# A change to a kernel

A Trainium2 kernel in raw Bass. Each change is traced through the code before it is run; then its result is given, and at the end why.

## The inputs

From the reference program:

~~~python
D_MODEL = 1024
BATCH = 1
SEQ = 512
DEPTH = 2
NORM_EPS = 1e-6
D_FF = 2816
D_MIX = D_MODEL
MLA_HEADS = 8
MLA_NOPE_DIM = 64
MLA_ROPE_DIM = 32
MLA_V_DIM = 64
MLA_QK_DIM = MLA_NOPE_DIM + MLA_ROPE_DIM
MLA_Q_RANK = 256
MLA_KV_RANK = 128
MLA_WIDTH = MLA_HEADS * MLA_V_DIM
ROPE_THETA = 10000.0
Q_BLOCK = 128
CONV_WIDTH = D_MIX // 4
CONV_KERNEL = 31
HY_WIDTH = D_MIX - MLA_WIDTH - CONV_WIDTH
HY_ORDER = 2
HY_SHORT_KERNEL = 3
HY_EMB_DIM = 33
HY_FILTER_DIM = 64
HY_FAST_DECAY_PCT = 0.3
HY_SLOW_DECAY_PCT = 1.5
HY_DECAY_TARGET = 1e-2
HY_FILTER_OUT = HY_ORDER * 2 * HY_WIDTH
IN_MLA_Q = MLA_Q_RANK
IN_MLA_KV = MLA_KV_RANK
IN_MLA_KPE = MLA_ROPE_DIM
IN_CONV = 2 * CONV_WIDTH
IN_HY = (HY_ORDER + 1) * HY_WIDTH
OFF_Q = 0
OFF_KV = OFF_Q + IN_MLA_Q
OFF_KPE = OFF_KV + IN_MLA_KV
OFF_CONV = OFF_KPE + IN_MLA_KPE
OFF_HY = OFF_CONV + IN_CONV
IN_COLS = OFF_HY + IN_HY
DEPTH_2 = 1
MEM_LEN = 256
HEAD_DIM = 64
NSA_HEADS = 16
NSA_KV_GROUPS = 4
CMP_LEN = 32
CMP_STRIDE = 16
def setup_inputs(seed=0):
    out = dict(first_inputs(seed))
    for name, value in second_inputs(seed + 1).items():
        if name != "x":
            out[name + "_2"] = value
    return out
def setup_inputs(seed=0):
    import zlib
    import numpy as np
    out = dict(_drawn_inputs(seed))
    spreads = {}
    factors = {'conv_ln_b': 2.895,
     'hy_filt_freq': 5.54,
     'g_mix_2': 3.128,
     'cmp_pos_k_2': 64.0,
     'cmp_pos_v_2': 64.0,
     'b_rg_a_2': 33.855,
     'b_rg_i_2': 8.0,
     'g_mem_2': 8.0,
     'g_mlp_2': 10.204,
     'g_final_2': 8.065,
     'conv_b_2': 3.632}
    for name, (base, spread) in spreads.items():
        noise = np.random.default_rng([zlib.crc32(name.encode()), seed]).standard_normal(out[name].shape)
        drawn = base * np.exp(spread * noise) if base else spread * noise
        out[name] = __import__('jax').numpy.asarray(drawn.astype(out[name].dtype))
    for name, factor in factors.items():
        out[name] = (out[name] * factor).astype(out[name].dtype)
    return out
~~~

## The kernel

This version passes the check below. Parts that the changes do not touch are left out, as marked.

~~~python
# ... lines 1 to 3 stand in the diff
import concourse.bass as bass
from concourse import mybir
F32 = mybir.dt.float32
F32R = mybir.dt.float32r
I32 = mybir.dt.int32
ALU = mybir.AluOpType
ACT = mybir.ActivationFunctionType
AX = mybir.AxisListType
P = 128
T = 512
TB = T // P
D = 1024
KC = D // P
# ... lines 17 to 21 left out
QK = NOPE + ROPE
# ... lines 23 to 25 left out
HYC = 256
HYF = 64
EMB = 33
MEM = 256
HEADS2, GROUPS = 16, 4
HD = 64
NCMP = (T - 32) // 16 + 1
# ... lines 33 to 38 stand in the diff
MAGIC = 1.5 * 2.0 ** 23
TWO_PI = (6.28125, 1.93500518798828125e-3, 3.0199159819567e-7)
NEG = -1e30
# ... lines 42 to 49 left out
    at, places = 0, {}
# ... lines 51 to 58 left out
def stream():
    first = {8: 0, 10: 0, 12: 0}
    out = []
    def add(k, n):
        out.append((k, first[k], n))
        first[k] += n
    def ffn(parts, per):
        for part in parts:
            add(8, per * part)
            add(part, 8)
    for _ in range(DEPTH):
        ffn(PARTS, 2)
        add(8, 14)
        add(8, 8)
# ... lines 73 to 81 stand in the diff
class Walk:
# ... lines 83 to 85 left out
    def gemm(self):
        self.n += 1
        self.m += 1
        return self.n - 1, self.m - 1
    def small(self):
        self.aux += 1
        self.m += 1
        return self.aux - 1, self.m - 1
# ... lines 94 to 98 left out
def build(nc, d):
    places, ncols = column_places()
    plan, _ = stream()
    ctx = ExitStack()
    with ctx:
# ... lines 104 to 106 left out
        K1 = 1024
        KB2 = T * 4
        X_AT, U_AT, RING_AT = 0, 16 * K1, 48 * K1
        H_AT = 96 * K1
        TMP_AT = 144 * K1
# ... lines 112 to 114 left out
        u_hi = place("u_hi", [P, KC, T], F32R, U_AT)
        u_lo = place("u_lo", [P, KC, T], F32R, U_AT + 16 * K1)
# ... lines 117 to 121 left out
        sq = [place(f"sq{i}", [P, T], F32, TMP_AT + i * KB2) for i in range(2)]
# ... lines 123 to 125 left out
        sg = [place(f"sg{i}", [P, T], F32, TMP_AT + (7 + i) * KB2) for i in range(2)]
        htmp = [place(f"htmp{i}", [P, T], F32, TMP_AT + (9 + i) * KB2) for i in range(2)]
        cosq = place("cosq", [P, T], F32, ROPE_AT)
        sinq = place("sinq", [P, T], F32, ROPE_AT + KB2)
        cols = place("cols", [P, ncols], F32, SMALL_AT)
        at = SMALL_AT + (ncols * 4 + 31) // 32 * 32
        ident = place("ident", [P, P], F32, at)
        ones = place("ones", [P, P], F32, at + 512)
        rot = place("rot", [P, P], F32, at + 1024)
        mx, nb, sums, e0, ri = (place(name, [P, 8, 8], F32, at + 1536 + 256 * k)
                                for k, name in enumerate(("mx", "nb", "sums", "e0", "ri")))
        assert at + 1536 + 5 * 256 <= 175 * K1
        R_AT = 175 * K1
        def mid(name, shape, at, dt=F32):
            return place(name, shape, dt, at)
# ... lines 141 to 173 left out
        pt = [mid(f"pt{i}", [P, 1, TB, P], U_AT + 2 * i * K1) for i in range(4)]
        y2 = mid("y2", [P, KC, T], R_AT)
        gm0 = mid("gm0", [P, KC, T], R_AT + 16 * K1)
# ... lines 177 to 181 left out
        rw = mid("rw", [P, T], H_AT + 29 * K1)
# ... lines 183 to 197 stand in the diff
        v2 = mid("v2", [P, 2, TB, 2, P], H_AT + 32 * K1)
        c_raw = mid("c_raw", [P, 4, T], H_AT + 40 * K1)
        w_c1 = mid("w_c1", [P, 16, 256], U_AT)
        c_dup = mid("c_dup", [P, GROUPS, T], U_AT + 16 * K1)
# ... lines 202 to 210 stand in the diff
        cmask = mid("cmask", [P, TB, CPAD], TMP_AT + 3 * KB2 + 768)
        causal = mid("causal", [P, P], TMP_AT + 3 * KB2 + 1280)
        cos_c = mid("cos_c", [HD, 2, GROUPS * NCMP], TMP_AT + 8 * KB2 + 768)
        out_t = mid("out_t", [P, KC, T], H_AT)
        psum = ctx.enter_context(nc.psum_tensor("psum", [P, 8 * T], F32))
        banks = [psum[:, T * i:T * i + T] for i in range(8)]
        ring = banks[0:4]
        score = [psum[:, T * i:T * i + 2 * T].rearrange("p (b n) -> p b n", b=2) for i in (4, 2)]
# ... lines 219 to 224 stand in the diff
        w_hi_ready = sem("w_hi_ready")
        w_split = sem("w_split")
        gemm_done = sem("gemm_done")
        aux_done = sem("aux_done")
        taken = [sem(f"taken{i}") for i in range(4)]
# ... lines 230 to 241 left out
        vec_ready = sem("vec_ready")
        act_ready = sem("act_ready")
        rope_done = sem("rope_done")
        s_full = sem("s_full")
        s_max = sem("s_max")
        exp_done = sem("exp_done")
        p_norm = sem("p_norm")
        t_full = sem("t_full")
        t_taken = sem("t_taken")
        pv_done = sem("pv_done")
        o_taken = sem("o_taken")
        consts_in = sem("consts_in")
        small_in = sem("small_in")
# ... lines 255 to 257 left out
        act_tick = sem("act_tick")
        out_written = sem("out_written")
        block = ctx.enter_context(nc.Block())
        def col(name, layer, k, rows=P):
            c = places[(name, layer) if layer is not None else name] + k
            return cols[0:rows, c:c + 1]
        def wait_taken(eng, m, i=None):
            eng.wait_ge(taken[m % 4], at_turn(m // 4 + 1, 1, i))
        def weights(n, k):
            hi = w_hi[n % SPLIT][:, 0:k * P].rearrange("p (k n) -> p k n", n=P)
            lo = w_lo[n % SPLIT][:, 0:k * P].rearrange("p (k n) -> p k n", n=P)
            return hi, lo
# ... lines 270 to 272 left out
        def unit(**kw):
            kw["rows"] = slice(0, P) if kw["kind"] == "cmp" else \
                slice(HD * (kw["head"] % 2), HD * (kw["head"] % 2) + HD)
            kw["closes"] = kw["kind"] == "cmp" or kw["head"] % 2 == 1 and kw["i"] == ORDER[-1]
            kw["opens"] = kw["kind"] == "cmp" or kw["head"] % 2 == 0 and kw["i"] == ORDER[0]
            kw["alone"] = kw["kind"] == "cmp"
            kw["chunks"] = [(t, 2 * CPAD) for t in range(TB)] if kw["kind"] == "cmp" else \
                [(c, P) for c in range(kw["n"] // P)]
            return kw
# ... lines 282 to 292 left out
        def nsa_units(compressed):
            out = []
# ... lines 295 to 301 stand in the diff
                                    gate=gates[:, :, 3 * hp:3 * hp + 6]
                                    .rearrange("p t (e k) -> p t e k", k=3)[:, :, :, 0]))
                    continue
                for i in ORDER:
                    n = P * (i + 1)
                    for h in (hp, hp + 1):
                        r = slice(HD * (h % 2), HD * (h % 2) + HD)
                        q = q2[r, h // 2, P * i:P * i + P]
                        out.append(unit(head=h, i=i, kind="pair", scale=HD ** -0.5, n=n, keep=prob2, pt=pt2,
                                        qk=[(b, q, k2[r, b, g, 0:n]) for b in range(2)],
                                        v=[[v2[:, b, j, g // 2, HD * (g % 2):HD * (g % 2) + HD]
                                            for j in range(i + 1)] for b in range(2)],
                                        gate=gates[:, i, 3 * h + 1:3 * h + 3]))
            return out
        def parts_of(units, s):
            return sum(len(u["v"]) for u in units[0:max(s, 0)])
# ... lines 318 to 377 left out
        def _(pe):
            w = Walk()
            def open_bank(m, i=None):
                if i is not None or m >= 4:
                    pe.wait_ge(taken[m % 4], at_turn(m // 4, 1, i))
                return ring[m % 4]
# ... lines 384 to 393 left out
            def of_u(ready=None):
                n, m = w.gemm()
                multiply(n, open_bank(m)[:, :], KC, lambda c: u_hi[:, c, :], lambda c: u_lo[:, c, :],
                         ready=ready)
# ... lines 398 to 442 left out
            def attention(units):
# ... lines 444 to 446 left out
                for s in range(len(units) + VALUES):
# ... lines 448 to 456 left out
                    if 0 <= s - TURN < len(units):
# ... lines 458 to 460 left out
                        for b in range(len(u["v"])):
                            pe.wait_ge(p_norm, p + b + 1)
# ... lines 463 to 474 stand in the diff
                        u, k = units[s - VALUES], u0 + s - VALUES
                        out = product[w.item % 2][u["rows"], :]
                        pe.wait_ge(t_taken, p0 + parts_of(units, s - VALUES + 1))
                        if w.item >= 2:
                            pe.wait_ge(o_taken, w.item - 1)
# ... lines 480 to 482 left out
                    elif s >= VALUES and (s - VALUES) % 2 == 1:
# ... lines 484 to 488 left out
                        for b in range(nb_):
                            for c in range(nc_):
                                last = b == nb_ - 1 and c == nc_ - 1
                                for u, k in both:
# ... lines 493 to 495 left out
                                    if last:
# ... lines 497 to 502 stand in the diff
            def rope_product(raw, rows, cols_, m_raw):
# ... lines 504 to 643 left out
                def project(j, i):
                    ready = u_arrives if i is None and j == 0 else None
                    multiply(w.n + j, open_bank(w.m + j, i)[:, :], KC, lambda c: u_hi[:, c, :],
                             lambda c: u_lo[:, c, :], i, ready, order=(4, 5, 6, 7, 0, 1, 2, 3))
# ... lines 648 to 666 left out
            for t in range(KC):
# ... lines 668 to 672 left out
                for k in range(2):
                    a, m = w.small()
                    pe.matmul(open_bank(m)[:, :], w_ra[:, k, t, :], xc[t % 2][:, :], start=True,
# ... lines 676 to 682 stand in the diff
            for k in range(2):
# ... lines 684 to 686 left out
            for k in range(2):
# ... lines 688 to 691 left out
                for tc in range(2):
                    for c in range(KC):
                        for q, (a_, b_) in enumerate(((mem_hi, hi), (mem_lo, hi), (mem_hi, lo))):
                            mm = pe.matmul(out[:, P * tc:P * tc + P], a_[:, c, P * tc:P * tc + P], b_[:, c, :],
                                           start=(c == 0 and q == 0), stop=(c == KC - 1 and q == 2),
                                           skip_group_check=True)
# ... lines 698 to 718 stand in the diff
                    rope_product(htmp[(k - 1) % 2][:, :], P, T, prev)
# ... lines 720 to 733 left out
            wait_taken(pe, src)
# ... lines 735 to 744 stand in the diff
                hid = []
# ... lines 746 to 764 left out
                else:
# ... lines 766 to 771 left out
                    mm.then_inc(aux_done, 1)
# ... lines 773 to 779 stand in the diff
                multiply(w.n + j, open_bank(w.m + j, i)[:, :], KC, lambda c: u_hi[:, c, :],
# ... lines 781 to 786 left out
        def _(act):
            w = Walk()
            def done(n, i=None):
                act.wait_ge(gemm_done, at_turn(n + 1, 4, i))
            def take(dst, src, m, func=ACT.Copy, **kw):
                return act.activation(dst, src, func, **kw).then_inc(taken[m % 4], 1)
            def small_load(dst, src):
                act.dma_start(dst, src).then_inc(small_in, 16)
                w.loads += 1
# ... lines 796 to 879 left out
            def attention(units):
                u0, p0 = w.unit, w.part
                for s in range(len(units) + TURN):
                    if s < len(units):
                        u, k = units[s], u0 + s
                        n, j = u["n"], k % 8
                        keep, sc = u["keep"][k % 4], score[s % 2]
                        act.wait_ge(s_max, k + 1)
# ... lines 888 to 901 stand in the diff
                    if s >= TURN:
                        u, k = units[s - TURN], u0 + s - TURN
                        p = p0 + parts_of(units, s - TURN)
                        if k >= 4:
                            act.wait_ge(pv_done, k - 3)
                        for b in range(len(u["v"])):
                            act.wait_ge(t_full, p + b + 1)
                            nch, rows = len(u["chunks"]), u["chunks"][0][1]
# ... lines 910 to 915 stand in the diff
            def small_done(a):
                act.wait_ge(aux_done, a + 1)
# ... lines 918 to 1065 left out
            for t in range(KC):
# ... lines 1067 to 1084 left out
                act.activation(th[:, :], rs[:, :], ACT.Tanh, scale=lamt[:, 7, t:t + 1]).then_inc(act_ready, 1)
# ... lines 1086 to 1101 stand in the diff
                take(kx[:, k, :], ring[m % 4][:, 0:MEM], m)
            for k in range(2):
                n, m = w.gemm()
# ... lines 1105 to 1125 stand in the diff
                        act.wait_ge(rope_done, w.rope)
# ... lines 1127 to 1139 left out
            take(sg[0][0:48, :], ring[m % 4][0:48, :], m, ACT.Sigmoid)
# ... lines 1141 to 1164 stand in the diff
                    small_done(a)
# ... lines 1166 to 1172 left out
                else:
                    for e in range(2):
# ... lines 1175 to 1177 left out
                        if e == 0:
                            act.activation(dst, src, ACT.Copy)
# ... lines 1180 to 1186 stand in the diff
            w.split += KC
# ... lines 1188 to 1193 left out
        def _(dve):
            w = Walk()
            links = [0]
            def step(ins):
                links[0] += 1
                ins.then_inc(dve_link, 1)
                return links[0]
            def link(ins):
                dve.wait_ge(dve_link, step(ins))
            def done(n, i=None):
                dve.wait_ge(gemm_done, at_turn(n + 1, 4, i))
            def small_done(a):
                dve.wait_ge(aux_done, a + 1)
            def arrived(ins):
                w.vec += 1
                return ins.then_inc(vec_ready, 1)
# ... lines 1210 to 1366 left out
            def rotate(raw, outs, cos, sin, rows, cols_, m_raw):
# ... lines 1368 to 1379 left out
                for k, (out, r0) in enumerate(outs):
# ... lines 1381 to 1384 left out
                    ins = dve.tensor_tensor(out, a_, b_, ALU.add)
# ... lines 1386 to 1388 left out
            def attention(units, take_tile):
                u0, p0, i0 = w.unit, w.part, w.item
                for s in range(len(units) + VALUES + 1):
                    if s < len(units):
# ... lines 1393 to 1395 left out
                        dve.wait_ge(s_full, k + 1)
                        if u["kind"] == "plain":
# ... lines 1398 to 1411 stand in the diff
                            mask = cmask[:, :, :].unsqueeze(2).broadcast_to([P, TB, 2, CPAD])
                            link(dve.tensor_tensor(each, each, mask, ALU.add))
                            link(dve.tensor_reduce(mx[:, j, :], rows_, AX.X, ALU.max))
# ... lines 1415 to 1421 stand in the diff
                    if 0 <= s - 1 < len(units):
# ... lines 1423 to 1425 left out
                        dve.wait_ge(exp_done, p0 + parts_of(units, s))
                        if u["kind"] == "plain":
# ... lines 1428 to 1443 stand in the diff
                            inv = ri[:, j, :].rearrange("p (t e) -> p t e", e=2)
                            link(dve.tensor_tensor(inv, inv, u["gate"], ALU.mult))
                            dve.tensor_tensor(rows_, rows_,
                                              ri[:, j, :].unsqueeze(2).broadcast_to([P, 2 * TB, CPAD]),
                                              ALU.mult).then_inc(p_norm, 1)
                    if s > VALUES and units[s - VALUES - 1]["closes"]:
                        dve.wait_ge(pv_done, u0 + s - VALUES)
                        if w.item:
# ... lines 1452 to 1457 stand in the diff
                def c(name, k, rows=P):
# ... lines 1459 to 1472 left out
                def convolve(count):
                    for tap in range(taps[0], taps[0] + count):
                        for t in range(2):
# ... lines 1476 to 1481 left out
                            else:
                                ins = dve.scalar_tensor_tensor(acc, src, c("conv_w", TAPS * t + tap), acc,
# ... lines 1484 to 1696 left out
            for t in range(KC):
# ... lines 1698 to 1713 left out
                link(dve.tensor_tensor_scan(rh[:, :], ra[:, :], isg[:, :], 0.0, ALU.mult, ALU.add))
# ... lines 1715 to 1722 stand in the diff
                 lows=[mem_lo[:, k, :] for k in range(KC)], highs=[mem_hi[:, k, :] for k in range(KC)], size=MEM)
# ... lines 1724 to 1744 stand in the diff
                    if item < 4:
# ... lines 1746 to 1750 left out
                prev = this
# ... lines 1752 to 1766 stand in the diff
# ... lines 1767 to 1775 left out
                if side == 0:
                    dve.wait_ge(small_in, 16 * w.loads)
                    flat = GROUPS * NCMP
                    rotate(htmp[0][0:HD, 0:flat],
# ... lines 1780 to 1790 stand in the diff
# ... lines 1791 to 1816 left out
    rot2 = np.zeros((P, P), f)
# ... lines 1818 to 1831 left out
    cc, sc = tables(np.arange(NCMP) * 16 + 31, HD)
    k["cos_c"] = np.stack([np.tile(cc, (1, GROUPS)), np.tile(sc, (1, GROUPS))], 1)
# ... lines 1834 to 1849 left out
    end = np.arange(NCMP) * 16 + 31
    cmask = np.full((T, CPAD), NEG)
# ... lines 1852 to 1859 left out
        gate, up, down = (a[f"{name}_w_{x}"][i] for x in ("gate", "up", "down"))
        first = 0
        for part in PARTS:
# ... lines 1863 to 1889 left out
    first = 0
    for part in PARTS2:
# ... lines 1892 to 1951 left out
~~~

## The check

Each version is built for the chip and then run in the instruction-level simulator with its race detector on. The run must end, and the outputs must be finite and agree with the reference within bounds. A version can fail by a data race, a semaphore race, a deadlock, NaN or inf, wrong values, a read of memory that it has not written, or a refusal by the build. The simulator fills memory that was never written with NaN and refuses most reads of bytes that still belong to an earlier tile.

## Change 1, to the kernel above

~~~diff
--- before.py
+++ after.py
@@ -1,3 +1,4 @@
+import itertools
 import math
 from contextlib import ExitStack
 import numpy as np
@@ -33,6 +34,10 @@
 CPAD = 32
 XHEADS = 4
 PARTS2 = (12, 12, 8)
+BLOCKS2 = (("gm2", 8), ("k", 4), ("q", 8), ("v", 4), ("g", 1), ("c", 4), ("gm0", 8))
+BESIDE = {4 * p + j: b for p in range(8) for j, b in enumerate(
+    ((("q", p + 1),) if p < 7 else (None,)) + (("gm0", p),) +
+    ((("gm2", 2 * p), ("gm2", 2 * p + 1)) if p < 4 else (("c", p - 4), None))) if b is not None}
 RING = 4
 SPLIT = 2
 SLOT = 12 * P
@@ -73,9 +78,13 @@
         ffn(PARTS, 2)
     add(8, 24)
     add(8, 6)
-    add(8, 8)
-    add(8, 21)
-    add(8, 8)
+    at = {}
+    for name, count in BLOCKS2:
+        at[name] = first[8]
+        first[8] += count
+    for name, i in [("k", i) for i in range(4)] + [("q", 0)] + [("v", i) for i in range(4)] + [("g", 0)] + \
+            [BESIDE[s] for s in sorted(BESIDE)]:
+        out.append((8, at[name] + i, 1))
     add(8, 8)
     ffn(PARTS2, 1)
     return out, first
@@ -183,15 +192,16 @@
         ra = mid("ra", [P, T], H_AT + 31 * K1)
         rh = mid("rh", [P, T], H_AT + 35 * K1)
         lamt = mid("lamt", [P, 8, KC], H_AT + 37 * K1)
-        mem_t = mid("mem_t", [P, KC, MEM], R_AT + 20 * K1)
+        mem_t = mid("mem_t", [P, KC, MEM], R_AT + 24 * K1)
         mem_hi = mid("mem_hi", [P, KC, MEM], H_AT + 8 * K1, F32R)
         mem_lo = mid("mem_lo", [P, KC, MEM], H_AT + 16 * K1, F32R)
         kx = mid("kx", [P, 2, MEM], H_AT + 24 * K1)
         vx = mid("vx", [P, 2, MEM], H_AT + 26 * K1)
         qx = mid("qx", [P, 2, T], H_AT + 28 * K1)
-        ox = mid("ox", [P, 2, T], H_AT + 32 * K1)
-        w_xo = mid("w_xo", [P, 2, D], H_AT + 36 * K1)
-        gm2 = [mid(f"gm2{i}", [P, T], H_AT + (44 + 2 * i) * K1) for i in range(2)]
+        ox = mid("ox", [P, 2, T], H_AT + 40 * K1)
+        w_xo = mid("w_xo", [P, 2, D], R_AT + 24 * K1)
+        gm2 = sg[1]
+        ptc = [mid(f"ptc{i}", [P, 1, TB, P], U_AT + 2 * i * K1) for i in range(4)]
         ptx = [mid(f"ptx{i}", [P, 1, TB, P], R_AT + (16 + 2 * i) * K1) for i in range(4)]
         q2 = mid("q2", [P, KC, T], H_AT)
         k2 = mid("k2", [P, 2, GROUPS, T], H_AT + 16 * K1)
@@ -202,9 +212,9 @@
         c_blk = mid("c_blk", [P, 16, GROUPS, NCMP], U_AT + 24 * K1)
         c_hid = mid("c_hid", [P, 2, GROUPS * NCMP], TMP_AT + 7 * KB2)
         w_c2 = mid("w_c2", [P, 2, HD], TMP_AT + 8 * KB2)
-        prob2 = [mid(f"prob2{i}", [P, 2, T], U_AT + 4 * i * K1) for i in range(4)]
-        pt2 = [mid(f"pt2{i}", [P, 2, TB, P], (H_AT + 40 * K1, U_AT + 16 * K1)[i // 2] + 4 * (i % 2) * K1)
-               for i in range(4)]
+        prob2 = [[mid(f"prob2{i}{b}", [P, T], RING_AT + (2 * i + b) * SLOT * 4 + KC * P * 4) for b in range(2)]
+                 for i in range(4)]
+        pt2 = [mid(f"pt2{i}", [P, 2, TB, P], TMP_AT + (4 + 2 * i) * KB2) for i in range(2)]
         k_cmp = mid("k_cmp", [P, GROUPS, 2, CPAD], TMP_AT + 10 * KB2)
         v_cmp = mid("v_cmp", [2 * CPAD, GROUPS, 2, HD], TMP_AT + 2 * KB2)
         gates = mid("gates", [P, TB, 48], TMP_AT + 3 * KB2)
@@ -219,6 +229,8 @@
         product = banks[0:2]
         turned = banks[6:8]
         gg, isg, th = (banks[4], banks[7]), banks[5], banks[6]
+        beside = (banks[0], banks[6])
+        pair_out, pair_turned = banks[1], banks[7]
         def sem(name):
             return ctx.enter_context(nc.semaphore(name))
         w_loaded = [sem(f"w_loaded{i}") for i in range(RING)]
@@ -295,7 +307,8 @@
             for hp in range(0, HEADS2, 2):
                 g = hp // (HEADS2 // GROUPS)
                 if compressed:
-                    out.append(unit(head=hp, i=None, kind="cmp", scale=HD ** -0.5, n=None, keep=prob2, pt=pt2,
+                    out.append(unit(head=hp, i=None, kind="cmp", scale=HD ** -0.5, n=None,
+                                    keep=[k_[0] for k_ in prob2], pt=ptc,
                                     qk=[(i, q2[:, hp // 2, P * i:P * i + P],
                                          k_cmp[:, g, :, :].rearrange("p e n -> p (e n)")) for i in range(TB)],
                                     v=[v_cmp[:, g, :, :].rearrange("p e c -> p (e c)")],
@@ -463,12 +476,7 @@
                             if p + b >= 2:
                                 pe.wait_ge(t_taken, p + b - 1)
                             for c, rows in u["chunks"]:
-                                if u["kind"] == "plain":
-                                    src = keep[:, P * c:P * c + P]
-                                elif u["kind"] == "pair":
-                                    src = keep[:, b, P * c:P * c + P]
-                                else:
-                                    src = keep[:, 0, rows * c:rows * c + rows]
+                                src = keep[:, rows * c:rows * c + rows]
                                 mm = pe.transpose(turned[(p + b) % 2][0:rows, P * c:P * c + P], src, ident[:, :])
                             mm.then_inc(t_full, 1)
                     if s >= VALUES and units[s - VALUES]["alone"]:
@@ -497,6 +505,100 @@
                                         mm.then_inc(pv_done, 1)
                         if both[1][0]["closes"]:
                             w.item += 1
+                w.unit += len(units)
+                w.part += parts_of(units, len(units))
+                pe.wait_ge(o_taken, w.item)
+            def pairs(units):
+                u0, p0 = w.unit, w.part
+                steps = len(units) // 2
+                for m in range(w.m - 4, w.m):
+                    wait_taken(pe, m)
+                def open_beside(m):
+                    wait_taken(pe, m - 2)
+                    return beside[m % 2]
+                raw = None
+                for s in range(steps + 2):
+                    now = [(units[2 * s + e], u0 + 2 * s + e) for e in range(2)] if s < steps else []
+                    last = [(units[2 * s - 2 + e], u0 + 2 * s - 2 + e) for e in range(2)] if 1 <= s <= steps else []
+                    if now:
+                        pe.wait_ge(exp_done, p0 + parts_of(units, 2 * s))
+                        pe.wait_ge(rope_done, w.rope)
+                        for b in range(2):
+                            for e, (u, _) in enumerate(now):
+                                mm = pe.matmul(score[e][:, b, 0:u["n"]], u["qk"][b][1], u["qk"][b][2], start=True,
+                                               stop=True, skip_group_check=True)
+                                if b == 1:
+                                    mm.then_inc(s_full, 1)
+                    chunks = iter(())
+                    m_now = None
+                    if s in BESIDE:
+                        n, m_now = w.gemm()
+                        bank = open_beside(m_now)
+                        pe.wait_ge(w_split, n + 1)
+                        hi, lo = weights(n, KC)
+                        chunks = iter(range(KC))
+                    def project(count):
+                        for c in itertools.islice(chunks, count):
+                            pe.matmul(bank[:, :], hi[:, c, :], u_hi[:, c, :], start=(c == 0), stop=False,
+                                      skip_group_check=True)
+                            pe.matmul(bank[:, :], hi[:, c, :], u_lo[:, c, :], start=False, stop=False,
+                                      skip_group_check=True)
+                            mm = pe.matmul(bank[:, :], lo[:, c, :], u_hi[:, c, :], start=False, stop=(c == KC - 1),
+                                           skip_group_check=True)
+                            if c == KC - 1:
+                                mm.then_inc(gemm_done, 1)
+                    def turn_part(e, b):
+                        u, k = last[e]
+                        p = p0 + parts_of(units, 2 * s - 2 + e) + b
+                        pe.wait_ge(p_norm, p + 1)
+                        pe.wait_ge(t_taken, p)
+                        for c, rows in u["chunks"]:
+                            mm = pe.transpose(pair_turned[:, P * c:P * c + P], u["keep"][k % 4][b][:, P * c:P * c + P],
+                                              ident[:, :])
+                        mm.then_inc(t_full, 1)
+                    project(2)
+                    if last:
+                        turn_part(0, 0)
+                    project(2)
+                    if last:
+                        turn_part(0, 1)
+                    project(1)
+                    if raw is not None:
+                        kind, t, m_raw = raw
+                        a, m = w.small()
+                        out = open_beside(m)
+                        if kind == "q":
+                            wait_taken(pe, m_raw)
+                            mm = pe.matmul(out[:, :], rot[:, :], htmp[t % 2][:, :], start=True, stop=True)
+                            w.rope += 1
+                        else:
+                            for c in range(2):
+                                mm = pe.matmul(out[:, :], w_xo[:, c, P * t:P * t + P], ox[:, c, :], start=(c == 0),
+                                               stop=(c == 1))
+                        mm.then_inc(aux_done, 1)
+                    if last:
+                        turn_part(1, 0)
+                    project(2)
+                    if last:
+                        turn_part(1, 1)
+                    project(1)
+                    if last:
+                        pe.wait_ge(t_taken, p0 + parts_of(units, 2 * s))
+                        if last[0][0]["opens"]:
+                            pe.wait_ge(o_taken, w.item)
+                        tiles = last[0][0]["i"] + 1
+                        for b in range(2):
+                            for c in range(tiles):
+                                end = b == 1 and c == tiles - 1
+                                for u, k in last:
+                                    mm = pe.matmul(pair_out[u["rows"], P * u["i"]:P * u["i"] + P], u["v"][b][c],
+                                                   u["pt"][k % 2][:, b, c, :], start=(b == 0 and c == 0), stop=end,
+                                                   skip_group_check=True)
+                                    if end:
+                                        mm.then_inc(pv_done, 1)
+                        if last[1][0]["closes"]:
+                            w.item += 1
+                    raw = (*BESIDE[s], m_now) if s in BESIDE and BESIDE[s][0] in ("q", "gm2") else None
                 w.unit += len(units)
                 w.part += parts_of(units, len(units))
                 pe.wait_ge(o_taken, w.item)
@@ -676,7 +778,7 @@
                               stop=True).then_inc(aux_done, 1)
             w.act += 2 * KC
             w.vec += KC
-            w.loads += 1
+            w.loads += 5
             for k in range(2):
                 of_u()
             norm(KC, size=MEM)
@@ -698,21 +800,10 @@
                 mm.then_inc(gemm_done, 1)
             attention(cross_units())
             pe.wait_ge(small_in, 16 * w.loads)
-            for t in range(KC):
-                of_u()
-                a, m = w.small()
-                out = open_bank(m)
-                for c in range(2):
-                    mm = pe.matmul(out[:, :], w_xo[:, c, P * t:P * t + P], ox[:, c, :], start=(c == 0),
-                                   stop=(c == 1))
-                mm.then_inc(aux_done, 1)
-            w.vec += KC
-            w.loads += 3
-            pe.wait_ge(small_in, 16 * w.loads)
             prev = None
-            for k in range(13):
+            for k in range(6):
                 this = None
-                if k < 12:
+                if k < 5:
                     of_u()
                     this = w.m - 1
                 if prev is not None:
@@ -735,10 +826,9 @@
             for t in range(TB):
                 mm = pe.transpose(out[:, 48 * t:48 * t + 48], sg[0][0:48, P * t:P * t + P], ident[0:48, 0:48])
             mm.then_inc(aux_done, 1)
-            for k in range(4 + KC):
-                of_u()
+            pairs(nsa_units(False))
             for side in range(2):
-                w.loads += 5 if side == 0 else 2
+                w.loads += 4 if side == 0 else 2
                 pe.wait_ge(small_in, 16 * w.loads)
                 w.vec += 1
                 pe.wait_ge(vec_ready, w.vec)
@@ -773,7 +863,6 @@
                     wait_taken(pe, m)
             pe.wait_ge(rope_done, w.rope)
             attention(nsa_units(True))
-            attention(nsa_units(False))
             w.split += KC
             def project2(j, i):
                 ready = u_arrives if i is None and j == 0 else None
@@ -888,14 +977,8 @@
                         if s >= 4:
                             act.wait_ge(t_full, p0 + parts_of(units, s - 3))
                         if u["kind"] == "cmp":
-                            flat = keep[:, 0, 0:2 * TB * CPAD]
+                            flat = keep[:, 0:2 * TB * CPAD]
                             act.activation(flat, flat, ACT.Exp, scale=u["scale"]).then_inc(exp_done, 1)
-                        elif u["kind"] == "pair":
-                            act.activation(e0[:, j, 0:1], nb[:, j, 1:2], ACT.Exp).then_inc(act_tick, 1)
-                            for b in range(2):
-                                act.activation(keep[:, b, 0:n], sc[:, b, 0:n], ACT.Exp, bias=nb[:, j, b:b + 1],
-                                               scale=u["scale"], accum_out=sums[:, j, b:b + 1])\
-                                   .then_inc(exp_done, 1)
                         else:
                             act.activation(keep[:, 0:n], sc[:, 0, 0:n], ACT.Exp, bias=nb[:, j, 0:1],
                                            scale=u["scale"], accum_out=sums[:, j, 0:1]).then_inc(exp_done, 1)
@@ -910,6 +993,69 @@
                             act.activation(u["pt"][k % 4][0:rows, b, 0:nch, :],
                                            turned[(p + b) % 2][0:rows, 0:P * nch]
                                            .rearrange("p (c q) -> p c q", q=P), ACT.Copy).then_inc(t_taken, 1)
+                w.unit += len(units)
+                w.part += parts_of(units, len(units))
+                w.item += sum(u["closes"] for u in units)
+            def pairs(units):
+                u0, p0 = w.unit, w.part
+                steps = len(units) // 2
+                raw = None
+                m_out = None
+                for s in range(steps + 2):
+                    if s in BESIDE:
+                        fresh = w.gemm()
+                    if raw is not None:
+                        kind, t, n, m = raw
+                        src = beside[m % 2]
+                        done(n)
+                        if kind == "q":
+                            act.wait_ge(rope_done, w.rope - 1)
+                            take(htmp[t % 2][:, :], src[:, :], m)
+                        elif kind == "gm2":
+                            if m_out is not None:
+                                wait_taken(act, m_out)
+                            take(gm2[:, :], src[:, :], m, ACT.Tanh, scale=0.5)
+                        elif kind == "gm0":
+                            take(gm0[:, t, :], src[:, :], m, ACT.Tanh, scale=0.5)
+                        else:
+                            take(c_raw[:, t, :], src[:, :], m)
+                        if kind in ("q", "gm2"):
+                            m_extra = w.small()[1]
+                            if kind == "q":
+                                w.rope += 1
+                            else:
+                                m_out = m_extra
+                    if s > max(BESIDE) + 1 and s == steps:
+                        small_load(w_c1[:, :, :], d["w_c1"][0])
+                        small_load(w_c2[:, :, :], d["w_c2"][0])
+                        small_load(cos_c[:, :, :], d["cos_c"])
+                        small_load(cmask[:, :, :], d["cmask"])
+                    for e in range(2):
+                        if 1 <= s <= steps:
+                            i = 2 * s - 2 + e
+                            u, k = units[i], u0 + i
+                            p = p0 + parts_of(units, i)
+                            if s >= 2:
+                                act.wait_ge(pv_done, u0 + 2 * s - 2)
+                            for b in range(2):
+                                act.wait_ge(t_full, p + b + 1)
+                                nch = len(u["chunks"])
+                                act.activation(u["pt"][k % 2][:, b, 0:nch, :],
+                                               pair_turned[:, 0:P * nch].rearrange("p (c q) -> p c q", q=P),
+                                               ACT.Copy).then_inc(t_taken, 1)
+                        if s < steps:
+                            u, k = units[2 * s + e], u0 + 2 * s + e
+                            j, n_ = k % 8, u["n"]
+                            keep, sc = u["keep"][k % 4], score[e]
+                            act.wait_ge(s_max, k + 1)
+                            if s >= 2:
+                                act.wait_ge(t_full, p0 + parts_of(units, 2 * s - 2))
+                            act.activation(e0[:, j, 0:1], nb[:, j, 1:2], ACT.Exp).then_inc(act_tick, 1)
+                            for b in range(2):
+                                act.activation(keep[b][:, 0:n_], sc[:, b, 0:n_], ACT.Exp, bias=nb[:, j, b:b + 1],
+                                               scale=u["scale"], accum_out=sums[:, j, b:b + 1])\
+                                   .then_inc(exp_done, 1)
+                    raw = (*BESIDE[s], *fresh) if s in BESIDE else None
                 w.unit += len(units)
                 w.part += parts_of(units, len(units))
                 w.item += sum(u["closes"] for u in units)
@@ -1086,16 +1232,21 @@
                 act.wait_ge(act_ready, w.act + 1)
                 act.activation(sqt[:, :], th[:, :], ACT.Sqrt).then_inc(act_ready, 1)
                 w.act += 2
+                if t == 2:
+                    small_load(rot[:, :], d["rot2"])
+                    small_load(cosq[:, :], d["cos2"])
+                    small_load(sinq[:, :], d["sin2"])
             w.vec += KC
             act.wait_ge(vec_ready, w.vec)
             act.wait_ge(small_in, 16 * w.loads)
-            small_load(w_xo[:, :, :], d["w_xo"])
             for k in range(2):
                 n, m = w.gemm()
                 done(n)
                 take(qx[:, k, :], ring[m % 4][:, :], m)
             norm([mem_t[:, c, :] for c in range(KC)], D, lambda c: None, [mem_hi[:, c, :] for c in range(KC)],
                  size=MEM)
+            small_load(w_xo[:, :, :], d["w_xo"])
+            small_load(causal[:, :], d["causal"])
             for k in range(2):
                 n, m = w.gemm()
                 done(n)
@@ -1105,21 +1256,9 @@
                 done(n)
                 take(vx[:, :, P * k:P * k + P], ring[m % 4][:, 0:MEM].rearrange("p (t c) -> p t c", c=P), m)
             attention(cross_units())
-            for t in range(KC):
-                n, m = w.gemm()
-                done(n)
-                if t >= 2:
-                    act.wait_ge(vec_ready, w.vec + t - 1)
-                take(gm2[t % 2][:, :], ring[m % 4][:, :], m, ACT.Sigmoid)
-                w.small()
-            w.vec += KC
-            small_load(rot[:, :], d["rot2"])
-            small_load(cosq[:, :], d["cos2"])
-            small_load(sinq[:, :], d["sin2"])
-            act.wait_ge(vec_ready, w.vec)
-            act.wait_ge(small_in, 16 * w.loads)
-            for k in range(13):
-                if k < 12:
+            act.wait_ge(o_taken, w.item)
+            for k in range(6):
+                if k < 5:
                     n, m = w.gemm()
                     done(n)
                     if k >= 2:
@@ -1141,24 +1280,12 @@
             a, m = w.small()
             small_done(a)
             take(gates[:, :, :], ring[m % 4][:, 0:48 * TB].rearrange("p (t c) -> p t c", c=48), m)
-            for k in range(4):
-                n, m = w.gemm()
-                done(n)
-                take(c_raw[:, k, :], ring[m % 4][:, :], m)
-            for k in range(KC):
-                n, m = w.gemm()
-                done(n)
-                take(gm0[:, k, :], ring[m % 4][:, :], m, ACT.Sigmoid)
+            pairs(nsa_units(False))
             for side in range(2):
                 if side == 1:
                     act.wait_ge(rope_done, w.rope)
-                small_load(w_c1[:, :, :], d["w_c1"][side])
-                small_load(w_c2[:, :, :], d["w_c2"][side])
-                if side == 0:
-                    act.dma_start(cos_c[:, :, :], d["cos_c"]).then_inc(small_in, 16)
-                    act.dma_start(cmask[:, :, :], d["cmask"]).then_inc(small_in, 16)
-                    act.dma_start(causal[:, :], d["causal"]).then_inc(small_in, 16)
-                    w.loads += 3
+                    small_load(w_c1[:, :, :], d["w_c1"][1])
+                    small_load(w_c2[:, :, :], d["w_c2"][1])
                 w.vec += 1
                 for mh in range(2):
                     a, m = w.small()
@@ -1180,7 +1307,6 @@
                         else:
                             take(dst, src, m)
             attention(nsa_units(True))
-            attention(nsa_units(False))
             act.wait_ge(o_taken, w.item)
             for c in range(KC):
                 act.activation(u_hi[:, c, :], y2[:, c, :], ACT.Copy).then_inc(u_hi_ready, 1)
@@ -1398,14 +1524,6 @@
                             link(dve.tensor_reduce(mx[:, j, 0:1], sc[:, 0, 0:n], AX.X, ALU.max))
                             dve.tensor_scalar(nb[:, j, 0:1], mx[:, j, 0:1], -u["scale"], None, ALU.mult)\
                                .then_inc(s_max, 1)
-                        elif u["kind"] == "pair":
-                            edge = sc[:, :, n - P:n]
-                            link(dve.tensor_tensor(edge, edge, causal[:, :].unsqueeze(1).broadcast_to([P, 2, P]),
-                                                   ALU.add))
-                            link(dve.tensor_reduce(mx[:, j, 0:2], sc[:, :, 0:n], AX.X, ALU.max))
-                            step(dve.tensor_scalar(nb[:, j, 0:1], mx[:, j, 0:1], -u["scale"], None, ALU.mult))
-                            dve.tensor_scalar(nb[:, j, 1:2], mx[:, j, 1:2], col("padfloor", None, u["i"]),
-                                              -u["scale"], ALU.max, ALU.mult).then_inc(s_max, 1)
                         else:
                             rows_ = sc[:, 0, 0:2 * TB * CPAD].rearrange("p (t n) -> p t n", n=CPAD)
                             each = sc[:, 0, 0:2 * TB * CPAD].rearrange("p (t e n) -> p t e n", e=2, n=CPAD)
@@ -1415,7 +1533,7 @@
                             link(dve.tensor_scalar(mx[:, j, :], mx[:, j, :], FLOOR, None, ALU.max))
                             if s >= 4:
                                 dve.wait_ge(t_full, p0 + parts_of(units, s - 3))
-                            dve.tensor_tensor(u["keep"][k % 4][:, 0, 0:2 * TB * CPAD]
+                            dve.tensor_tensor(u["keep"][k % 4][:, 0:2 * TB * CPAD]
                                               .rearrange("p (t n) -> p t n", n=CPAD), rows_,
                                               mx[:, j, :].unsqueeze(2).broadcast_to([P, 2 * TB, CPAD]),
                                               ALU.subtract).then_inc(s_max, 1)
@@ -1428,16 +1546,8 @@
                             link(dve.reciprocal(ri[:, j, 0:1], sums[:, j, 0:1]))
                             dve.tensor_scalar(keep[:, 0:n], keep[:, 0:n], ri[:, j, 0:1], None, ALU.mult)\
                                .then_inc(p_norm, 1)
-                        elif u["kind"] == "pair":
-                            link(dve.scalar_tensor_tensor(sums[:, j, 1:2], e0[:, j, 0:1],
-                                                          col("npad", None, u["i"]), sums[:, j, 1:2],
-                                                          ALU.mult, ALU.add))
-                            link(dve.reciprocal(ri[:, j, 0:2], sums[:, j, 0:2]))
-                            for b in range(2):
-                                dve.tensor_scalar(keep[:, b, 0:n], keep[:, b, 0:n], ri[:, j, b:b + 1],
-                                                  u["gate"][:, b:b + 1], ALU.mult, ALU.mult).then_inc(p_norm, 1)
                         else:
-                            rows_ = keep[:, 0, 0:2 * TB * CPAD].rearrange("p (t n) -> p t n", n=CPAD)
+                            rows_ = keep[:, 0:2 * TB * CPAD].rearrange("p (t n) -> p t n", n=CPAD)
                             link(dve.tensor_reduce(sums[:, j, :], rows_, AX.X, ALU.add))
                             link(dve.tensor_scalar(sums[:, j, :], sums[:, j, :], 1e-30, None, ALU.max))
                             link(dve.reciprocal(ri[:, j, :], sums[:, j, :]))
@@ -1452,6 +1562,61 @@
                             dve.wait_ge(o_taken, w.item)
                         take_tile(w.item - i0, product[w.item % 2][:, :]).then_inc(o_taken, 1)
                         w.item += 1
+                w.unit += len(units)
+                w.part += parts_of(units, len(units))
+            def pairs(units, take_tile):
+                u0, p0, i0 = w.unit, w.part, w.item
+                steps = len(units) // 2
+                raw = None
+                for s in range(steps + 2):
+                    if s in BESIDE:
+                        m_now = w.gemm()[1]
+                    for e in range(2 if s < steps else 0):
+                        u, k = units[2 * s + e], u0 + 2 * s + e
+                        j, n = k % 8, u["n"]
+                        sc = score[e]
+                        edge = sc[:, :, n - P:n]
+                        dve.wait_ge(s_full, k + 1)
+                        link(dve.tensor_tensor(edge, edge, causal[:, :].unsqueeze(1).broadcast_to([P, 2, P]), ALU.add))
+                        link(dve.tensor_reduce(mx[:, j, 0:2], sc[:, :, 0:n], AX.X, ALU.max))
+                        step(dve.tensor_scalar(nb[:, j, 0:1], mx[:, j, 0:1], -u["scale"], None, ALU.mult))
+                        dve.tensor_scalar(nb[:, j, 1:2], mx[:, j, 1:2], col("padfloor", None, u["i"]),
+                                          -u["scale"], ALU.max, ALU.mult).then_inc(s_max, 1)
+                    if s >= 2 and units[2 * s - 3]["closes"]:
+                        dve.wait_ge(pv_done, u0 + 2 * s - 2)
+                        take_tile(w.item - i0, pair_out[:, :]).then_inc(o_taken, 1)
+                        w.item += 1
+                    if raw is not None:
+                        kind, t, m_raw = raw
+                        a, m = w.small()
+                        out = beside[m % 2][:, :]
+                        wait_taken(dve, m_raw)
+                        if kind == "q":
+                            step(dve.tensor_tensor(sq[0][:, :], htmp[t % 2][:, :], cosq[:, :], ALU.mult))
+                            dve.wait_ge(aux_done, a + 1)
+                            link(dve.tensor_tensor(out, out, sinq[:, :], ALU.mult))
+                            dve.tensor_tensor(q2[:, t, :], out, sq[0][:, :], ALU.add).then_inc(taken[m % 4], 1)
+                            wait_taken(dve, m)
+                            dve.sem_inc(rope_done, 1)
+                            w.rope += 1
+                        else:
+                            dve.wait_ge(aux_done, a + 1)
+                            link(dve.scalar_tensor_tensor(out, gm2[:, :], 1.0, out, ALU.add, ALU.mult))
+                            dve.scalar_tensor_tensor(y2[:, t, :], out, 0.5, y2[:, t, :], ALU.mult,
+                                                     ALU.add).then_inc(taken[m % 4], 1)
+                            wait_taken(dve, m)
+                    for e in range(2 if s < steps else 0):
+                        u, k = units[2 * s + e], u0 + 2 * s + e
+                        j, n = k % 8, u["n"]
+                        dve.wait_ge(exp_done, p0 + parts_of(units, 2 * s + e + 1))
+                        link(dve.scalar_tensor_tensor(sums[:, j, 1:2], e0[:, j, 0:1], col("npad", None, u["i"]),
+                                                      sums[:, j, 1:2], ALU.mult, ALU.add))
+                        link(dve.reciprocal(ri[:, j, 0:2], sums[:, j, 0:2]))
+                        for b in range(2):
+                            keep = u["keep"][k % 4][b][:, 0:n]
+                            dve.tensor_scalar(keep, keep, ri[:, j, b:b + 1], u["gate"][:, b:b + 1], ALU.mult,
+                                              ALU.mult).then_inc(p_norm, 1)
+                    raw = (*BESIDE[s], m_now) if s in BESIDE and BESIDE[s][0] in ("q", "gm2") else None
                 w.unit += len(units)
                 w.part += parts_of(units, len(units))
             def mixer(layer):
@@ -1715,8 +1880,9 @@
                 arrived(dve.tensor_tensor(y2[:, t, :], rh[:, :], g[:, :], ALU.mult))
                 w.act += 2
             w.n, w.m, w.aux = n0 + 3 * KC, m0 + 5 * KC, w.aux + 2 * KC
+            w.loads += 3
             dve.wait_ge(small_in, 16 * w.loads)
-            w.loads += 1
+            w.loads += 2
             w.n += 2
             w.m += 2
             norm([mem_t[:, k, :] for k in range(KC)], lambda k: col("g_mem", None, k),
@@ -1724,21 +1890,11 @@
             w.n += 4
             w.m += 4
             attention(cross_units(), lambda tile, src: dve.tensor_copy(ox[:, tile, :], src))
-            for t in range(KC):
-                _, m_g = w.gemm()
-                a, m = w.small()
-                wait_taken(dve, m_g)
-                small_done(a)
-                dve.tensor_tensor(sq[t % 2][:, :], ring[m % 4][:, :], gm2[t % 2][:, :], ALU.mult)\
-                   .then_inc(taken[m % 4], 1)
-                wait_taken(dve, m)
-                arrived(dve.tensor_tensor(y2[:, t, :], y2[:, t, :], sq[t % 2][:, :], ALU.add))
-            w.loads += 3
             dve.wait_ge(small_in, 16 * w.loads)
             prev = None
-            for k in range(13):
+            for k in range(6):
                 this = None
-                if k < 12:
+                if k < 5:
                     this = w.gemm()[1]
                 if prev is not None:
                     item = k - 1
@@ -1752,15 +1908,16 @@
             for k in range(5):
                 w.gemm()
                 w.small()
-            w.n += 4 + KC
-            w.m += 4 + KC
-            gathered = w.m - KC - 1
+            def merge(tile, src):
+                link(dve.scalar_tensor_tensor(src, gm0[:, tile, :], 1.0, src, ALU.add, ALU.mult))
+                return dve.scalar_tensor_tensor(y2[:, tile, :], src, 0.5, y2[:, tile, :], ALU.mult, ALU.add)
+            pairs(nsa_units(False), merge)
             wait_taken(dve, w.m - 1)
             dve.wait_ge(rope_done, w.rope)
             step(dve.memset(k_cmp[:, :, :, :], 0.0))
             step(dve.memset(v_cmp[:, :, :, :], 0.0))
             for side in range(2):
-                w.loads += 5 if side == 0 else 2
+                w.loads += 4 if side == 0 else 2
                 for g in range(GROUPS):
                     src = c_raw[HD * (g % 2):HD * (g % 2) + HD, 2 * side + g // 2, :]
                     step(dve.tensor_copy(c_dup[0:HD, g, :], src))
@@ -1780,11 +1937,7 @@
                            [(k_cmp[HD * half:HD * half + HD, :, half, 0:NCMP], 0)
                             for half in range(2)], cos_c[:, 0, :], cos_c[:, 1, :], HD, flat, m_raw)
             wait_taken(dve, m_raw)
-            def merge(tile, src):
-                link(dve.tensor_tensor(sq[0][:, :], src, gm0[:, tile, :], ALU.mult))
-                return dve.tensor_tensor(y2[:, tile, :], y2[:, tile, :], sq[0][:, :], ALU.add)
             attention(nsa_units(True), merge)
-            attention(nsa_units(False), merge)
             dve.wait_ge(o_taken, w.item)
             for c in range(KC):
                 dve.wait_ge(u_hi_ready, w.split + 1)
~~~

### Trace

1. The hunks in order.
- Tables: `BLOCKS2` and `BESIDE`; `stream()` emits the 37 mixer weight tiles in a new order.
- SBUF: `mem_t` and `w_xo` to R_AT+24K, `ox` to H_AT+40K, `gm2 = sg[1]`, new `ptc`. `prob2` goes into ring slot tails and `pt2` to TMP_AT+4..8 KB2.
- PSUM: `beside` (banks 0, 6), `pair_out` (1), `pair_turned` (7).
- PE, ACT and DVE each get `pairs()`, replacing the pair branch, the w_xo loop, and the q, c and gm0 loops.
- Loads: rot2/cos2/sin2 at t==2, w_xo and causal after the memory norm, the first w_c1 set at the end of `pairs`. Gates become tanh.

2. Is the weight order consistent? `BLOCKS2` sums to 8+4+8+4+1+4+8 = 37, equal to the old 8+21+8. `BESIDE` holds 7 q, 8 gm0, 8 gm2 and 4 c, which is 27; with k0-3, q0, v0-3 and g the total is 37. Steps 19, 23, 27, 28 and 31 are absent. The six-trip loop makes five gemms (k0-3, q0), v and g follow, then `pairs`. The order agrees.

3. Do tails of ring slots collide with weights? A slot is 12·128·4 = 6144 B. An eight-tile weight fills 4096 B; `prob2` takes the last 2048 B, exactly [P,512] F32. RING 4 plus hi and lo of SPLIT 2 is eight slots, matching the indices 0..7 and the 48K from RING_AT to H_AT. The next 12-tile weights come after 8 output tiles and 12 FFN tiles, beyond the ring's reach during the compressed attention. The placement and load lines are left out; the arithmetic closes.

4. Bank use in `pairs`. score[0] is banks 4,5 and score[1] is 2,3, so with 0, 6, 1, 7 all eight are distinct. PE first waits the last four `taken`. `open_beside(m)` waits m-2, the last holder of that bank. Step 3: gemm g+2 after gemm g and small g+1 at step 2; bank g%2 waits `taken` of g, which ACT gives at its step 3 after `done(n)`. The small g+3 waits g+1, which DVE incremented in its step 2. Each turn of `taken[m%4]` is thereby ordered after the one before.

5. Do the counters agree? All engines call `w.gemm()` before the previous step's `w.small()`. PE and DVE call small for raw kinds q and gm2; ACT does so under `if kind in ("q", "gm2")`. That is 27 gemms and 15 smalls on each.

6. Does a cycle of waits exist? In step s PE issues scores, then turns of s-1, which need `p_norm` from DVE step s-1. `turn_part(0,1)` needs `t_taken` from ACT step s, whose earlier take of gm2 needs `m_out`, released by DVE at s-1. The small product needs only ACT's take and older smalls. ACT's exp of e=0 needs `s_max`, which DVE issues before its raw work. DVE's raw work needs `aux_done`, which PE reaches before `turn_part(1,0)`. ACT's e=1 copies then follow, then exp, then DVE normalises. No edge returns.

7. Buffer reuse, middle trip s=10. ACT overwrites keep of units 16,17 after `t_full` for `parts_of(units, 18)`, which covers them. `pt2[k%2]` waits `pv_done` u0+18, covering units 16 and 17. Bank 7 is rewritten after `wait_ge(t_taken, p)`. Scores are rewritten after `exp_done` of all prior parts. These close.

8. The output tile. Pair p closes at step 4p+3, its PV runs at PE step 4p+4, and DVE takes it at s=4p+5: `units[2 * s - 3]["closes"]` selects unit 2(4p+3)+1. The next opening PV is in PE step 4p+5 and waits `o_taken`; PE sent its scores first. For p=7 DVE takes at s=33, the last trip of range(34). gm0[p] is written by ACT at 4p+2, before the `t_taken` increments leading to that `pv_done`. `start=True` for a later i clears bits of finished columns only, not data, as the Trainium skill's PSUM page states; the two heads lie in different quadrants.

9. Early overwrites. gm0[4] begins at R_AT+24K, over `w_xo`. Its gemm is slot 17 and ACT's take waits for it; the last w_xo matmul is at PE step 16. c_raw[0] at H_AT+40K covers `ox`, gemm slot 18: the same order. `w_c1` covers u_hi, loaded at s=32 after ACT's `done` for c3 at s=31. `cos_c` and `w_c2` cover gm2, last read at DVE step 16. `pt2[1]` covers sg[0], read by gate transposes before ACT's `small_done`.

10. q rotation. q p+1 is projected at step 4p, rotated at 4p+1, and first read at 4p+4; PE waits `rope_done, w.rope` each step. ACT's `w.rope - 1` covers htmp[t-2]. DVE waits the product, and `link` covers both the sq write and the sine multiply, so no same-engine read is left unguarded.

11. Values and legality. (tanh(z/2)+1)·0.5 is the sigmoid; both `scalar_tensor_tensor` forms give (g+1)·out, then 0.5·out + y2. Each has one PSUM input. DVE waits `m_raw` before reading gm2. The y2 updates are waited through `taken` or `o_taken`. Compressed attention uses the same `merge`, so its tanh gate is interpreted alike.

12. Load counts. ACT issues 3 plus 2; PE adds 5, DVE 3 then 2. Then 4 (w_c1, w_c2, cos_c, cmask) and 2, on all. ACT waits the first three before issuing more, so later increments cannot stand in for them. All removed `vec_ready` increments lose their `w.vec += KC` on PE and ACT too.

13. Does `small_load(w_xo)` overwrite `mem_t` while DVE still forms lows? ACT issues it directly after its norm, whose body is left out. Taking `mem_hi` as its outputs, ACT's last copy would follow DVE's scaling of chunk 7; whether lows then read a temporary or `mem_t` is unseen. `causal` lies at byte 1280 of its temporary; a norm of size 256 uses 1024 B of a [P,T] row. This stays open, without a printed fault. Likewise the tenants of R_AT+28K are left out.

14. After `pairs`, does the return to `ring` reuse bank 0 early? `open_bank(M)` waits only M-4, while bank 0's last holder may be M-2. ACT took M-2 at step 30 and M-1 at step 31, before exps whose `p_norm` PE waited on at steps 31 and 32. That orders it.

15. Weighing: every printed wait, count and address closes. The riskiest access is w_xo over mem_t, whose deciding lines are left out; gm0 over w_xo, the riskiest printed one, closes by `done(n)`. The forecast is a pass, with a DMA race as the chief alternative.

Verdict before the run: it passes the check (chance of passing: 75 in 100).

### Result

The version passed the check. It also gave the right result on a Trainium2 chip.

## Why change 1 passed

A near version failed with a data race:

~~~text
RaceCondition: Single-core race (core 0)
READ(q2_150) without proper synchronization with prior op WRITE(q2_150) which is DVE instruction #1610, but this READ is only synchronized with DVE instructions through #1609.
Prior Instruction I-21692 : DVE TensorTensor wait:S[taken2]>=124 out=[dt.float32@q2_150_set:[[4096, 128], [1, 512]]] in=[dt.float32@sq0_62_set:[[512, 128], [1, 512]], dt.float32@sq1_63_set:[[512, 128], [1, 512]]] op=AluOpType.add  update:S[rope_done]++1
[cut]
~~~

From that version to this one:

~~~diff
--- before.py
+++ after.py
@@ -523,4 +523,5 @@
                     if now:
                         pe.wait_ge(exp_done, p0 + parts_of(units, 2 * s))
+                        pe.wait_ge(rope_done, w.rope)
                         for b in range(2):
                             for e, (u, _) in enumerate(now):
@@ -570,4 +571,5 @@
                             wait_taken(pe, m_raw)
                             mm = pe.matmul(out[:, :], rot[:, :], htmp[t % 2][:, :], start=True, stop=True)
+                            w.rope += 1
                         else:
                             for c in range(2):
@@ -1008,6 +1010,5 @@
                         done(n)
                         if kind == "q":
-                            if t >= 2:
-                                act.wait_ge(rope_done, w.rope - 1)
+                            act.wait_ge(rope_done, w.rope - 1)
                             take(htmp[t % 2][:, :], src[:, :], m)
                         elif kind == "gm2":
~~~

The code's easiest break is the PE score matmul in `pairs`, which reads `q2` tiles that DVE rotates shortly before. Tile 0 is projected as the fifth gemm of the six-trip loop and read at step 0. The guard is `pe.wait_ge(rope_done, w.rope)`, placed before the scores in every step.

The near version lacked that wait and the `w.rope += 1` beside the rotation product. It also skipped ACT's `rope_done` wait for `t` below 2, which guards `htmp` and not `q2`. Its message names the write: a DVE TensorTensor on `q2_150` with inputs `sq0_62` and `sq1_63` that does `S[rope_done]++1`. The add in `pairs` takes `out` and `sq[0]` and increments `taken`, so the write is `rotate`'s add, which makes tile 0 the likely one. The reader is not named; it is likely PE's first score matmul, ordered only through DVE #1609, one short of #1610.

Waiting on `taken` could not cover it here, because DVE's last `taken` increment before the step 0 scores is on the multiply ahead of that write, and the write itself signals only through `rope_done`. With the wait, step 0 covers tile 0. With the count, later steps cover tiles 1 to 7: tile p+1 is rotated at step 4p+1 and first read at 4p+4. The rule, from the message and the code, is that a read on another engine must be ordered after the completion of the write it reads, here by a wait on a semaphore that is raised only once that write has completed. The version also gave the right result on the chip; the near version on a chip is not run.

The trace in hindsight. The forecast was right. Step 10 decided it by naming the `rope_done` wait in each step, though it traced only tiles p+1 and not tile 0, the likely tile of the near failure. Step 4 is false in "gemm g+2 after gemm g and small g+1 at step 2": the raw item at step 2 is gm0, so no small runs there and DVE raises no `taken` in its step 2, and step 3 holds gemm g+1 and small g+2, which waits g. The bank order still holds. Steps 3 and 13 rested on left-out lines; the pass settles, for the simulator, the ring-tail placement and `w_xo` over `mem_t`.

To carry over. When a projection and its rotation are moved beside the attention that reads them, check for every tile, the one made before the loop included, that the first score matmul waits on a semaphore raised only once the rotation's final write is done and that the reader's count includes it.
